# A change to a kernel

A Trainium2 kernel in raw Bass. Each change is traced through the code before it is run; then its result is given, and at the end why.

## The inputs

From the reference program:

~~~python
D_MODEL = 1024
BATCH = 1
SEQ = 512
DEPTH = 1
GDN_HEADS = 8
GDN_HEAD_DIM = 128
GDN_WIDTH = GDN_HEADS * GDN_HEAD_DIM
GDN_CHUNK = 64
CONV_K = 5
DIL_GROUPS = ((128, 1), (512, 4), (2048, 16))
DIL_N_GROUPS = 3
DIL_HEADS_PER_GROUP = 4
DIL_HEADS = DIL_N_GROUPS * DIL_HEADS_PER_GROUP
DIL_HEAD_DIM = 128
DIL_WIDTH = DIL_HEADS * DIL_HEAD_DIM
DIL_OUT_WIDTH = DIL_HEADS_PER_GROUP * DIL_HEAD_DIM
DIL_BLOCK = 64
REL_BUCKETS = 32
REL_MAX_DIST = 1024
D_FF = 4 * D_MODEL
EPS = 1e-6
NEG = -1e30
C_QA = 0
C_KA = C_QA + GDN_WIDTH
C_VA = C_KA + GDN_WIDTH
C_ZA = C_VA + GDN_WIDTH
C_AF = C_ZA + GDN_WIDTH
C_AB = C_AF + GDN_HEADS
C_BF = C_AB + GDN_HEADS
C_BB = C_BF + GDN_HEADS
C_QB = C_BB + GDN_HEADS
C_KB = C_QB + DIL_WIDTH
C_VB = C_KB + DIL_WIDTH
C_GA = C_VB + DIL_WIDTH
C_GB = C_GA + D_MODEL
IN_COLS = C_GB + D_MODEL
GRID_W = 64
HEAD_DIM = 64
RWKV_HEADS = 8
RWKV_WIDTH = RWKV_HEADS * HEAD_DIM
DECAY_RANK = 64
ICLR_RANK = 64
GATE_RANK = 128
NA_HEADS = 8
N_GROUPS = 4
def setup_inputs(seed=0):
    out = dict(first_inputs(seed))
    for name, value in second_inputs(seed + 1).items():
        if name != "x":
            out[name + "_2"] = value
    return out
def setup_inputs(seed=0):
    import zlib
    import numpy as np
    out = dict(_drawn_inputs(seed))
    spreads = {}
    factors = {'norm1_g_2': 5.305,
     'w_up_f_2': 3.574,
     'w_up_b_2': 3.596,
     'k_a_2': 2.777,
     'lnx_g_2': 64.0,
     'lnx_b_2': 64.0,
     'q_gain_2': 25.886,
     'k_gain_2': 27.119,
     'rpb_2': 31.662,
     'b_gate_2': 25.955,
     'norm2_g_2': 11.932,
     'b_router_group_2': 64.0,
     'b_router_expert_2': 28.2,
     'k_k_2': 7.341}
    for name, (base, spread) in spreads.items():
        noise = np.random.default_rng([zlib.crc32(name.encode()), seed]).standard_normal(out[name].shape)
        drawn = base * np.exp(spread * noise) if base else spread * noise
        out[name] = __import__('jax').numpy.asarray(drawn.astype(out[name].dtype))
    for name, factor in factors.items():
        out[name] = (out[name] * factor).astype(out[name].dtype)
    return out
~~~

## The kernel

This version passes the check below. Parts that the changes do not touch are left out, as marked.

~~~python
import math
from contextlib import ExitStack, contextmanager
from collections import namedtuple
import numpy as np
import concourse.bass as bass
from concourse import mybir
F32 = mybir.dt.float32
F32R = mybir.dt.float32r
ALU = mybir.AluOpType
ACT = mybir.ActivationFunctionType
AX = mybir.AxisListType.X
U32 = mybir.dt.uint32
ds = bass.ds
P = 128
T = 512
NT = T // P
D = 1024
KT = D // P
# ... lines 19 to 21 left out
GH, GD = 8, 128
C_QA, C_KA, C_VA, C_ZA, C_AB = 0, 1024, 2048, 3072, 4096
C_QB = 4128
DG, DHG = 3, 4
DW = DG * DHG * P
C_KB, C_VB = C_QB + DW, C_QB + 2 * DW
C_GA, C_GB = C_QB + 3 * DW, C_QB + 3 * DW + D
# ... lines 29 to 33 left out
N_Q, N_K, N_V = 1920, 2432, 2944
N_GA, N_GB = 3456, 4480
NAROW, NAR = 64, 8
NEXP, NGRP, DE = 32, 4, 256
# ... lines 38 to 98 left out
def bcast_rows(row, n, width, parts=P):
# ... lines 100 to 113 left out
class Phase:
# ... lines 115 to 122 left out
    def sem(self, name):
        self.used.append(self.nc.alloc_semaphore(name=f"{self.name}_{name}"))
# ... lines 125 to 127 left out
    def sb(self, name, shape, dt=F32):
        return self.ctx.enter_context(self.nc.sbuf_tensor(f"{self.name}_{name}", shape, dt))
    def banks(self, n=8):
        return [self.ctx.enter_context(self.nc.psum_tensor(f"{self.name}_bank{i}", [P, 512], F32)) for i in range(n)]
    def block(self):
        return self.ctx.enter_context(self.nc.Block())
# ... lines 134 to 140 left out
def norm_phase(nc, G, name, gain, first=None, gains=None, parts=None, early=()):
# ... lines 142 to 148 left out
        bank = ph.banks()
        block = ph.block()
# ... lines 151 to 253 left out
def attention_phase(nc, G, w_in, rel_bias, hot, band, lines_dram, early):
    W9, CH = 9, 10
    with Phase(nc, "att", "small line_mm lines_ready lines_out toep h_h h_l hi lo proj copied logits logits_taken "
# ... lines 257 to 259 left out
        hh = ph.sb("hh", [P, KT, T], F32R)
        hl = ph.sb("hl", [P, KT, T], F32R)
# ... lines 262 to 271 left out
        bank = ph.banks()
        block = ph.block()
# ... lines 274 to 281 left out
        cols = [(C_QB, C_KB)[m % 2] + (m // 2) * DHG * P if m < 6 else C_VB + (m - 6) * DHG * P for m in range(W9)]
        order = (0, 1, 6, 2, 3, 4, 7, 5, 8)
# ... lines 284 to 323 left out
        def _(pe):
            def chunk(i, c):
# ... lines 326 to 337 left out
                else:
                    pe.wait_ge(s.lo, i * W9 + W9)
                    sig = slice((c - 6) * P, (c - 5) * P)
# ... lines 341 to 343 left out
            def logits(a, tail=False):
# ... lines 345 to 359 left out
            def values(a):
# ... lines 361 to 365 left out
                for j in range(6):
                    sig, g = (j, 0) if j < 4 else (rho, j - 3)
# ... lines 368 to 519 left out
def products(pe, bank, left, right, pairs, start=True, stop=True):
    for n, (l, r) in enumerate(pairs):
        pe.matmul(bank, left(0, l), right(0, r), start=(start and n == 0), stop=False)
        pe.matmul(bank, left(0, l), right(1, r), start=False, stop=False)
        ins = pe.matmul(bank, left(1, l), right(0, r), start=False, stop=(stop and n == len(pairs) - 1))
    return ins
HB = 16
# ... lines 527 to 530 left out
def gdn_phase(nc, G, w_in, dt_row, alog_row, convw, norm_col, hh, hl, gc_dram, nt_dram, inv_dram, early, gate_cols, gates_dram, logits_back):
    with Phase(nc, "gdn", "small h_h h_l ab abs_ sc1 sc2 sc3 gd cum cums expd gt turned gts gc_out gcb hi lo proj conv sq vs zs "
# ... lines 533 to 565 left out
        low = ph.sb("low", [64, HB, HB])
        one = ph.sb("one", [64, HB, HB])
        bank = ph.banks()
        block = ph.block()
        xr, yr, hr = (a.rearrange("p a b -> p (a b)") for a in (G.X[:], G.Y[:], G.hT[:]))
        TW = xr.rearrange("p (b m n c) -> p b m n c", b=2, m=4, n=NT)
        AN, CT, BT, CN = range(4)
        NTm = yr[:, 0:2048].rearrange("p (b d n c) -> p b d n c", b=2, d=2, n=NT)
        AqT = yr[:, 2048:4096].rearrange("p (b d n c) -> p b d n c", b=2, d=2, n=NT)
        kdec = hr[:, 0:2048].rearrange("p (b d n c) -> p b d n c", b=2, d=2, n=NT)
# ... lines 576 to 582 stand in the diff
        tmp = spare[:, 384:768].rearrange("p (m t c) -> p m t c", m=6, t=NT)
        gd = spare[:, 768:832].rearrange("p (c t) -> p c t", t=NT)
        dtb, alog = spare[:, 832:848], spare[:, 848:864]
        cols = (None, C_KA, C_QA, C_VA, C_ZA)
# ... lines 587 to 595 left out
            return st if d == 0 else NT - 1 - st
# ... lines 597 to 618 stand in the diff
                if r >= nblocks:
                    return
                if r < 2:
# ... lines 622 to 629 stand in the diff
                    sp.wait_ge(s.dx, 2 * h)
# ... lines 631 to 633 left out
            def store(u):
                sp.wait_ge(s.gs, u + 1)
                sp.dma_start(gates_dram[u // 2, :, u % 2, :], gst[:]).then_inc(s.gate_out, 16)
            load(0)
# ... lines 638 to 640 left out
            sp.dma_start(na[:], norm_col).then_inc(s.small, 16)
# ... lines 642 to 651 stand in the diff
                    sp.wait_ge(s.nt, 2 * h + 2)
# ... lines 653 to 656 left out
                    sp.wait_ge(s.nt_out, 128 * (h + 1))
# ... lines 658 to 671 stand in the diff
                        sp.wait_ge(s.inv_in, 128 * h)
# ... lines 673 to 679 left out
                    for b in range(NBLK):
                        c0 = slice(b * HB, (b + 1) * HB)
# ... lines 682 to 705 stand in the diff
        @block.gpsimd
        def _(pool):
            c = Chain(pool, s.pchain)
            def lower(r):
                if r < nblocks:
                    pool.wait_ge(s.hi, r + 1)
                    pool.tensor_tensor(ws[:, r % 2, 1], raw[r], ws[:, r % 2, 0], ALU.subtract).then_inc(s.lo, 1)
            def solve(h, between=None):
                pool.wait_ge(s.nt_out, 128 * (h + 1))
                pool.tensor_tensor(NTm[:, h % 2, 0], NTm[:, h % 2, 0], NTm[:, h % 2, 1], ALU.add).then_inc(s.nadd, 1)
                X = XX[:, 0]
# ... lines 717 to 722 left out
                for j in range(1, HB - 1):
# ... lines 724 to 729 left out
                    c.link(pool.tensor_tensor(X[:, j + 1:HB, 0:j], X[:, j + 1:HB, 0:j], prod, ALU.subtract))
                pool.tensor_copy(XX[:, 1], X.rearrange("q i j -> q j i")).then_inc(s.sub, 1)
                c.clear()
            lower(0)
            pool.memset(low[:], 0.0)
            c.link(pool.memset(one[:], 0.0))
            for j in range(HB):
                if j:
                    pool.memset(low[:, j, 0:j], 1.0)
                ins = pool.memset(one[:, j, j:j + 1], 1.0)
            c.link(ins)
# ... lines 741 to 757 stand in the diff
                        pool.wait_ge(s.o, h - 1)
                    elif h == 0:
# ... lines 760 to 764 left out
                    for d in range(2):
# ... lines 766 to 784 stand in the diff
                        pool.tensor_tensor(kdec[:, h % 2, d], ktok[:], each4(sm[:, h, K_EGL, d, :]), ALU.mult).then_inc(s.kdec, 1)
        @block.tensor
# ... lines 787 to 793 stand in the diff
                for _ in range(n):
                    if not todo:
                        return
                    r, k = todo.pop(0)
                    if k == 0:
                        pe.wait_ge(s.lo, r + 1)
                        if r >= 2:
                            pe.wait_ge(*emptied(r - 2))
                    if r == 0:
                        pe.wait_ge(s.h_l, k + 1)
                    ins = products(pe, bank[r % 2][:, :], lambda part, k: ws[:, r % 2, part, k, :], lambda part, k: (hh, hl)[part][:, k, :],
                                   [(k, k)], start=(k == 0), stop=(k == KT - 1))
                    if k == KT - 1:
                        ins.then_inc(s.proj, 1)
# ... lines 808 to 920 left out
            for p in periods:
                i, h, g = stages(p)
                todo = list(project(p))
                if p == -2:
# ... lines 925 to 929 left out
                    fill(8)
                    pe.wait_ge(s.gt, 1)
                    pe.transpose(bank[4][:, 0:P], gt[:].rearrange("p h m d n -> p (h m d n)"), G.c("ident")).then_inc(s.turned, 1)
                    fill(8)
# ... lines 934 to 937 left out
# ... lines 938 to 949 stand in the diff
                if 0 <= p - 1 < GH and p != GH - 1:
                    norm(p - 1)
                fill(1 if few else 2)
                if i is not None:
                    x_mm(i, 1)
                    fill(3 if few else 6)
# ... lines 956 to 959 left out
                fill(4)
# ... lines 961 to 974 left out
        def _(act):
            c = Chain(act, s.achain)
            def higher(r):
                if r < nblocks:
                    act.wait_ge(w_ready[r % 2], 16 * (r // 2) + 16)
                    if r >= 2:
                        act.wait_ge(s.proj, r - 1)
                    act.activation(ws[:, r % 2, 0], raw[r], ACT.Copy).then_inc(s.hi, 1)
            def silu(g, b):
# ... lines 984 to 986 left out
                else:
# ... lines 988 to 998 stand in the diff
                act.activation(gst[:], bank[r % 2][:, :], ACT.Copy).then_inc(s.gs, 1)
# ... lines 1000 to 1004 left out
            for k in range(KT):
                act.activation(hh[:, k, :], G.hT[:, k, :], ACT.Copy).then_inc(s.h_h, 1)
                if k == 3:
# ... lines 1008 to 1017 stand in the diff
# ... lines 1018 to 1038 left out
                if 0 <= p - 1 < GH:
# ... lines 1040 to 1042 left out
                    act.activation(ornb[:], bank[4][:, :], ACT.Ln, bias=G.eps[:, 0:1], scale=1.0 / P).then_inc(s.orl, 1)
# ... lines 1044 to 1056 stand in the diff
                        act.wait_ge(s.kdec, 2 * h)
                    act.activation(ktok[:], four(bank[7]), ACT.Copy).then_inc(s.ktok, 1)
                    act.wait_ge(s.vtr, h + 1)
# ... lines 1060 to 1074 stand in the diff
                    take_u(i, 0)
                    take_u(i, 1)
                if p == -2:
                    act.wait_ge(s.cums, 2)
                    act.activation(smv[K_NEG], smv[K_GC], ACT.Exp).then_inc(s.expd, 1)
# ... lines 1080 to 1086 stand in the diff
                    silu(g, 1)
# ... lines 1088 to 1098 stand in the diff
                c.clear()
        @block.vector
        def _(dve):
            c = Chain(dve, s.chain)
            todo = []
            def convolve(n):
                for _ in range(n):
                    if not todo:
# ... lines 1107 to 1113 stand in the diff
                            dve.wait_ge(s.vtr, g)
# ... lines 1115 to 1132 left out
            def take_yz(i, l):
                A, C, B, N = (TW[:, i % 2, m] for m in (AN, CT, BT, CN))
# ... lines 1135 to 1137 left out
                if l < 2:
                    c.link(dve.tensor_tensor(N, N, four(bank[3]), ALU.subtract))
                    dve.tensor_tensor(A, N, over4(G.c("ma", l * P, (l + 1) * P)), ALU.mult).then_inc(s.an, 1)
                dve.tensor_tensor(C, C, four(bank[2]), ALU.subtract).then_inc(s.ct, 1)
                dve.wait_ge(s.ct, 3 * i + l + 1)
                if l == 2:
                    dve.tensor_tensor(A, C, over4(G.c("leh")), ALU.mult).then_inc(s.w0, 1)
# ... lines 1145 to 1192 left out
            for k in range(KT):
                dve.wait_ge(s.h_h, k + 1)
                dve.tensor_tensor(hl[:, k, :], G.hT[:, k, :], hh[:, k, :], ALU.subtract).then_inc(s.h_l, 1)
# ... lines 1196 to 1215 left out
            for p in periods:
                i, h, g = stages(p)
                todo = [(g, b, tap) for b in range(3) for tap in (2, 0, 1, 3, 4)] if g is not None else []
                if p == -2:
# ... lines 1220 to 1225 left out
                    dve.tensor_tensor(smv[K_EGL], tot, smv[K_GC], ALU.subtract).then_inc(s.cums, 1)
# ... lines 1227 to 1257 left out
                if i is not None:
                    take_yz(i, 2)
# ... lines 1260 to 1280 stand in the diff
        @block.sync
# ... lines 1282 to 1292 stand in the diff
                sp.dma_start(wb[:, q % 2], vb[:, :, c0]).then_inc(b_ready[q % 2], 16)
            def load_logits(q):
                if q < 2:
                    sp.sem_inc(sg_ready[q], 16)
                else:
                    sp.wait_ge(s.mixed, q - 1)
# ... lines 1299 to 1312 stand in the diff
        @block.gpsimd
        def _(pool):
            def low_a(q):
                pool.wait_ge(s.a_h, q + 1)
                pool.tensor_tensor(was[:, q % 2, 1], wa[q % 2], was[:, q % 2, 0], ALU.subtract).then_inc(s.a_l, 1)
# ... lines 1318 to 1341 stand in the diff
                    ins = products(pe, bank[2 * j][:, :], lambda part, k: was[:, j, part, k, :],
                                   lambda part, k: ol[:, k, :] if part else oh[:, k, :], [(k, k)], start=(k == 0), stop=(k == ka - 1))
                ins.then_inc(s.a_mm, 1)
                pe.wait_ge(s.b_l, q + 1)
                for k in range(kb):
                    if q == 0:
                        pe.wait_ge(s.o_l, ka + k + 1)
                    ins = products(pe, bank[2 * j + 1][:, :], lambda part, k: wbs[:, j, part, k, :],
                                   lambda part, k: ol[:, ka + k, :] if part else oh[:, ka + k, :], [(k, k)], start=(k == 0), stop=(k == kb - 1))
                ins.then_inc(s.b_mm, 1)
        @block.scalar
        def _(act):
            def high_a(q):
                act.wait_ge(a_ready[q % 2], 16 * (q // 2) + 16)
                if q >= 2:
                    act.wait_ge(s.a_mm, q - 1)
                act.activation(was[:, q % 2, 0], wa[q % 2], ACT.Copy).then_inc(s.a_h, 1)
            def high_b(q):
                act.wait_ge(b_ready[q % 2], 16 * (q // 2) + 16)
                if q >= 2:
                    act.wait_ge(s.b_mm, q - 1)
                act.activation(wbs[:, q % 2, 0], wb[:, q % 2], ACT.Copy).then_inc(s.b_h, 1)
# ... lines 1364 to 1391 stand in the diff
                high_b(q)
# ... lines 1393 to 1409 stand in the diff
                dve.tensor_tensor(G.mT[:, q, :], sg[:, j, 0, :], sg[:, j, 1, :], ALU.add).then_inc(s.mixed, 1)
def merge_phase(nc, G, name, w_a, w_b, wg_dram, cols, w_out, gate_bias, parts, gate_room, ready, rooms):
    ka, kb = w_a.shape[0] // P, w_b.shape[0] // P
    with Phase(nc, name, "o_h o_l gate_h gate_l a_h a_l b_h b_l gate_mm a_mm b_mm sig part mixed bias_in next_in") as ph:
        s = ph.s
        a_ready, b_ready, g_ready = (ph.sems(n, 2) for n in ("a_ready", "b_ready", "g_ready"))
        was = ph.sb("was", [P, 2, ka, P], F32R)
        wbs = ph.sb("wbs", [P, 2, kb, P], F32R)
        wgs = ph.sb("wgs", [P, 3, 2, KT, P], F32R)
# ... lines 1419 to 1421 left out
        bank = ph.banks()
        block = ph.block()
        va, vb, vg = (w.rearrange("(k p) c -> p k c", p=P) for w in (w_a, w_b, wg_dram))
        hh, hl = parts
        sg_room, wb_room, out_room = rooms
        xr, hr = (t[:].rearrange("p a b -> p (a b)") for t in (G.X, G.hT))
        wg = [hr[:, a * D:a * D + D].rearrange("p (k c) -> p k c", k=KT) for a in gate_room]
        wa = [hr[:, a * D:a * D + ka * P].rearrange("p (k c) -> p k c", k=ka) for a in range(4) if a not in gate_room]
        wb = xr[:, wb_room * D:wb_room * D + 2 * kb * P].rearrange("p (j k c) -> p j k c", j=2, k=kb)
        sg = xr[:, sg_room * D:(sg_room + 2) * D].rearrange("p (j n t) -> p j n t", j=2, n=2)
# ... lines 1432 to 1435 left out
        def _(sp):
            def load_gates(q):
                for n in range(2):
                    u = unit(q, n)
                    if u < 2 and ready == 0:
                        sp.sem_inc(g_ready[n], 16)
# ... lines 1442 to 1444 left out
                    sp.dma_start(wg[n], vg[:, :, cols[n] + q * P:cols[n] + (q + 1) * P]).then_inc(g_ready[n], 16)
            def load_branches(q):
                c0 = slice(q * P, (q + 1) * P)
                if q == 0 and ready:
                    sp.sem_inc(a_ready[0], 16)
                else:
                    if q >= 2:
                        sp.wait_ge(s.a_l, q - 1)
                        sp.wait_ge(s.b_l, q - 1)
                    sp.dma_start(wa[q % 2], va[:, :, c0]).then_inc(a_ready[q % 2], 16)
# ... lines 1455 to 1468 left out
            for k in range(2):
                if k:
                    sp.wait_ge(s.b_l, KT)
                sp.dma_start(G.X[:, out_room[k], :], w_out[k * P:(k + 1) * P, :]).then_inc(s.next_in, 16)
            sp.wait_ge(s.next_in, 32)
# ... lines 1474 to 1530 left out
        def _(act):
# ... lines 1532 to 1548 left out
            def split(k):
                act.activation(oh[:, k, :], branch[k], ACT.Copy).then_inc(s.o_h, 1)
            def sigmoids(q):
                if q >= 2:
                    act.wait_ge(s.mixed, q - 1)
                for n in range(2):
                    act.wait_ge(s.gate_mm, unit(q, n) + 1)
                    act.activation(sg[:, q % 2, n, :], bank[4 * (q % 2) + 2 + n][:, :], ACT.Sigmoid,
                                   bias=gb[:, q, n:n + 1] if gate_bias is not None else 0.0).then_inc(s.sig, 1)
# ... lines 1558 to 1596 left out
def out_phase(nc, G, name, w_out, rows, gain, ms, out_room, branch_gain=None, parts=None, first_up=None, rows_dram=None, router=None):
    with Phase(nc, name, "w_h w_l m_h m_l done bsq mean broot gain_in x_ready xsq xroot h_ready turned parted up_in up_h up_l "
# ... lines 1599 to 1604 left out
        bank = ph.banks()
        block = ph.block()
# ... lines 1607 to 1619 left out
        def _(sp):
            def load(k):
                if k < 2:
                    sp.sem_inc(w_ready[k], 16)
                    return
                if k >= 4:
                    sp.wait_ge(s.w_l, k - 3)
                sp.dma_start(wr[:, out_room[k % 4], :], w_out[k * P:(k + 1) * P, :]).then_inc(w_ready[k % 4], 16)
# ... lines 1628 to 1828 left out
        bank = ph.banks()
        block = ph.block()
        last = groups // 2 - 1
# ... lines 1832 to 2001 left out
def router_phase(nc, G, lg, rows, expert, place, weight, weights):
    NR, PAD, ROUND = NGRP + NEXP, 16, 8388608.0
# ... lines 2004 to 2021 left out
        bank = ph.banks(3)
        block = ph.block()
# ... lines 2024 to 2147 left out
        bank = ph.banks()
        block = ph.block()
# ... lines 2150 to 2155 left out
        order = [0, 1, 2] + [n for m in range(6) for n in (NEXP // 2 + m, 3 + 2 * m, 4 + 2 * m)]
# ... lines 2157 to 2323 left out
        block = ph.block()
# ... lines 2325 to 2364 left out
        bank = ph.banks()
        block = ph.block()
# ... lines 2367 to 2369 left out
        cols = (N_Q, N_K, N_V)
        wv = w_in.rearrange("(k p) c -> p k c", p=P)
        last = 3 * PAIR
        @block.sync
        def _(sp):
            def load(r):
                if r < 2:
                    sp.sem_inc(w_ready[r], 16)
                elif r < last:
                    sp.wait_ge(s.lo, r - 1)
                    c0 = cols[r % 3] + r // 3 * P
                    sp.dma_start(wr[:, r % 2], wv[:, :, c0:c0 + P]).then_inc(w_ready[r % 2], 16)
# ... lines 2382 to 2407 left out
            def fill(n):
                for _ in range(n):
                    if not todo:
                        return
                    i, b, k = todo.pop(0)
                    r = 3 * i + b
                    if k == 0:
                        pe.wait_ge(s.lo, r + 1)
                        if b == 0 and i:
                            pe.wait_ge(s.vtok, i)
                        elif b == 1 and i:
                            pe.wait_ge(s.lnd, 2 * i)
                        elif b == 2:
                            pe.wait_ge(s.lnd, 2 * i + 1)
                    ins = products(pe, bank[b % 2][:, :], lambda part, k: ws[:, r % 2, part, k, :], lambda part, k: (hh, hl)[part][:, k, :],
                                   [(k, k)], start=(k == 0), stop=(k == KT - 1))
                    if k == KT - 1:
                        ins.then_inc(s.proj, 1)
# ... lines 2426 to 2489 left out
            def higher(r):
                if r < last:
                    act.wait_ge(w_ready[r % 2], 16 * (r // 2) + 16)
                    if r >= 2:
                        act.wait_ge(s.proj, r - 1)
                    act.activation(ws[:, r % 2, 0], wr[:, r % 2], ACT.Copy).then_inc(s.hi, 1)
# ... lines 2496 to 2628 left out
def rwkv_phase(nc, G, w_in, A, hh, hl, ob_dram, nt_dram, inv_dram, early, gate_cols, gate_bias):
    HR, PAIR, LORA = 64, 4, 3
    with Phase(nc, "rw", "w_in small set_ spill hi lo proj mid shift th up lwa sg af cum ex sq ssq rnl rn ar bz gr_n ntm nt_out nt_in "
# ... lines 2632 to 2666 left out
        bank = ph.banks()
        block = ph.block()
# ... lines 2669 to 2691 left out
        nblocks = first_gate + 4
# ... lines 2693 to 2719 left out
            def load(q):
                if q < 2:
                    sp.sem_inc(s.w_in, 16)
                elif q < nblocks:
                    if q > 2:
                        sp.wait_ge(s.lo, q)
                    sp.dma_start(wr[:], wv[:, :, column(q):column(q) + P]).then_inc(s.w_in, 16)
# ... lines 2727 to 2773 left out
        def _(pool):
            c = Chain(pool, s.pchain)
            def lower(q):
                if q < nblocks:
                    pool.wait_ge(s.hi, q + 1)
                    pool.tensor_tensor(ws[:, q % 2, 1], raw[q] if q < 2 else wr[:], ws[:, q % 2, 0], ALU.subtract).then_inc(s.lo, 1)
# ... lines 2780 to 2790 left out
            def solve(g):
                X = XX[:, 0]
                pool.wait_ge(s.nt_in, 32 * (g + 1))
                c.link(pool.tensor_copy(M[0:64], blk[:].rearrange("q j i -> q i j")))
                if g:
                    pool.wait_ge(s.inv_out, 128 * g)
                c.link(pool.tensor_scalar(X, M[:], -1.0, None, ALU.mult))
                c.link(pool.memset(X.rearrange("q i j -> q (i j)")[:, 0:HB * HB:HB + 1], 1.0))
                for j in range(1, HB - 1):
                    n = HB - 1 - j
                    prod = outer[:, 0:n * j].rearrange("q (r c) -> q r c", c=j)
                    c.link(pool.tensor_tensor(prod, M[:, j + 1:HB, j:j + 1].to_broadcast([P, n, j]),
                                              X[:, j:j + 1, 0:j].to_broadcast([P, n, j]), ALU.mult))
                    c.link(pool.tensor_tensor(X[:, j + 1:HB, 0:j], X[:, j + 1:HB, 0:j], prod, ALU.subtract))
                pool.tensor_copy(XX[:, 1], X.rearrange("q i j -> q j i")).then_inc(s.sub, 1)
                c.clear()
# ... lines 2807 to 2845 left out
            def fill(n):
                for _ in range(n):
                    if not todo:
                        return
                    q, k = todo.pop(0)
                    if k == 0:
                        pe.wait_ge(s.lo, q + 1)
                        if q >= first_gate + 2:
                            pe.wait_ge(s.gs, q - first_gate - 1)
                        elif q >= 2:
                            pe.wait_ge(s.shift, q - 1)
                        g = (q - LORA) // 3
                        if g > 0 and (q - LORA) % 3 == 0 and q <= first_gate:
                            pe.wait_ge(s.tok, 7 * g)
                            pe.wait_ge(s.vb, g)
                    ins = products(pe, bank[q % 2][:, :], lambda part, k: ws[:, q % 2, part, k, :], lambda part, k: (hh, hl)[part][:, k, :],
                                   [(k, k)], start=(k == 0), stop=(k == KT - 1))
                    if k == KT - 1:
                        ins.then_inc(s.proj, 1)
# ... lines 2865 to 3134 left out
            def higher(q):
                if q < nblocks:
                    act.wait_ge(s.w_in, 16 * q + 16)
                    if q >= 2:
                        act.wait_ge(s.proj, q - 1)
                    act.activation(ws[:, q % 2, 0], raw[q] if q < 2 else wr[:], ACT.Copy).then_inc(s.hi, 1)
# ... lines 3141 to 3168 left out
            def gate(u):
                act.wait_ge(s.proj, first_gate + u + 1)
                act.activation(gates[:, u], bank[(first_gate + u) % 2][:, :], ACT.Sigmoid, bias=gb[:, u // 2, u % 2:u % 2 + 1]).then_inc(s.gs, 1)
# ... lines 3172 to 3274 left out
        def _(dve):
# ... lines 3276 to 3310 left out
            def scales(g):
                b = g % 2
                last = [ft[:, b, d, R_].rearrange("p (n c) -> p n c", n=NT)[:, :, (P - 1, 0)[d]:(P, 1)[d]] for d in range(2)]
# ... lines 3314 to 3497 left out
def branches(nc, G, n):
    with nc.sbuf_tensor(f"obT{n}", [P, NT, T], F32) as G.obT, nc.sbuf_tensor(f"oaT{n}", [P, KT, T], F32) as G.oaT:
        yield
def build(nc, A, out):
# ... lines 3502 to 3505 left out
    gates_dram = nc.dram_tensor("gate_logits", (KT, P, 2, T), F32, kind="Internal").ap()
# ... lines 3507 to 3512 left out
    with ExitStack() as ctx:
        G = Shared()
        G.const = ctx.enter_context(nc.sbuf_tensor("const", [P, NCONST], F32))
        G.X = ctx.enter_context(nc.sbuf_tensor("X", [P, NT, D], F32))
        G.hT = ctx.enter_context(nc.sbuf_tensor("hT", [P, KT, T], F32))
        G.c = lambda n, a=0, b=None: G.const[:, CC[n][0] + a:CC[n][0] + (CC[n][1] if b is None else b)]
        G.eps = ctx.enter_context(nc.sbuf_tensor("eps", [P, 4], F32))
        G.Y = ctx.enter_context(nc.sbuf_tensor("Y", [P, NT, D], F32))
        G.row_sums = ctx.enter_context(nc.sbuf_tensor("row_sums", [P, 6, NT], F32))
        G.mT = G.Y[:].rearrange("p t (a c) -> p (t a) c", a=2)
        room = G.Y[:].rearrange("p t d -> p (t d)")[:, 0:2048].rearrange("p (b k c) -> p b k c", b=2, k=KT)
        wi = A.w_in[0].rearrange("(k p) c -> p k c", p=P)
        def block(view, c0):
            return view[:, :, c0:c0 + P]
        logits = G.X[:].rearrange("p a b -> p (a b)")[:, 0:2 * D].rearrange("p (j n t) -> p j n t", j=2, n=2)
        def at(a):
            return G.hT[:].rearrange("p k t -> p (k t)")[:, a * D:a * D + D].rearrange("p (k c) -> p k c", k=KT)
        norm_phase(nc, G, "n1", A.ln_mix_pre, (A.x, A.const),
                   early=[(room[:, n], wi[:, :, c0:c0 + P], 0) for n, c0 in enumerate((C_QB, C_KB))])
        with nc.sbuf_tensor("obT1", [P, NT, T], F32) as G.obT:
            wab, first = gdn_early(G)
            attention_phase(nc, G, A.w_in[0], A.rel_bias, A.hot, A.band, lines_dram,
                            [(first[0], block(wi, C_KA)), (wab, wi[:, :, C_AB:C_AB + 32]), (first[1], block(wi, C_QA))])
# ... lines 3536 to 3545 stand in the diff
        with nc.sbuf_tensor("split1", [P, KT, 2, T], F32R) as ms, nc.sbuf_tensor("hh3", [P, KT, T], F32R) as hh, \
                nc.sbuf_tensor("hl3", [P, KT, T], F32R) as hl, nc.sbuf_tensor("wu", [P, KT, DE], F32) as wu:
            out_phase(nc, G, "o1", A.w_out[0], A.x[0], A.ln_mlp_pre, ms, (3, 2, 0, 1), A.ln_mix_post, (hh, hl), (wu, w1[:, :, 0:DE]))
            ffn_phase(nc, G, DF // DE, lambda g: w1[:, :, ds(g * DE, DE)], lambda g: group_of(w2, g), hh, hl, wu, ms, gains,
                      (A.ln_mlp_post, A.norm1_g))
        w_in2 = A.w_in_2[0]
        wi2 = w_in2.rearrange("(k p) c -> p k c", p=P)
        with branches(nc, G, 2):
            with nc.sbuf_tensor("hh2", [P, KT, T], F32R) as hh, nc.sbuf_tensor("hl2", [P, KT, T], F32R) as hl:
                norm_phase(nc, G, "n3", None, None, gains, (hh, hl),
                           [(room[:, n], wi2[:, :, c0:c0 + P], 0) for n, c0 in enumerate((N_Q, N_K))])
# ... lines 3557 to 3562 left out
        logits = ctx.enter_context(nc.sbuf_tensor("logits", [P, NT, NGRP + NEXP], F32))
        with nc.sbuf_tensor("split2", [P, KT, 2, T], F32R) as ms:
# ... lines 3565 to 3598 left out
~~~

## The check

Each version is built for the chip and then run in the instruction-level simulator with its race detector on. The run must end, and the outputs must be finite and agree with the reference within bounds. A version can fail by a data race, a semaphore race, a deadlock, NaN or inf, wrong values, a read of memory that it has not written, or a refusal by the build. The simulator fills memory that was never written with NaN and refuses most reads of bytes that still belong to an earlier tile.

## Change 1, to the kernel above

~~~diff
--- before.py
+++ after.py
@@ -576,7 +576,7 @@
         qe = hr[:, 2048:4096].rearrange("p (b d t) -> p b d t", b=2, d=2)
         spare = Xs[:].rearrange("p d n c -> p (d n c)")
         wab, first = gdn_early(G)
-        units = 2 * KT - 2
+        units = 2 * KT
         nblocks = 4 * GH + units
         raw = [first[0], first[1]] + [wr[:, r % 2] for r in range(2, nblocks)]
         ab = spare[:, 256:384].rearrange("p (t c) -> p t c", t=NT)
@@ -597,22 +597,21 @@
         def stages(p):
             return [h if 0 <= h < GH else None for h in (p, p + 1, p + 2)]
         periods = range(-2, GH + 1)
-        def place_of(r):
-            return ((r + 1) // 5, (r + 1) % 5) if r < 5 * GH - 1 else (GH, 0)
-        def unit_of(r):
-            return (r + 1) // 5 - 1 if r < 5 * GH - 1 else r - (4 * GH)
-        def block_of(u):
-            return 5 * u + 4 if u < GH - 1 else 4 * GH + u
+        gates_in = [()] + [range(a, z) for a, z in ((0, 1), (1, 4), (4, 5), (5, 6), (6, 7), (7, 8), (8, 9), (9, 12), (12, 14), (14, 16))]
+        order = []
+        begun = []
+        for g in range(GH + 3):
+            begun.append(len(order))
+            order += [(g, 0, u) for u in gates_in[g]]
+            if g < GH:
+                order += [(g, b, None) for b in range(1, 5)]
+        begun.append(len(order))
+        number = {(g, b) if b else u: r for r, (g, b, u) in enumerate(order)}
         def emptied(r):
-            g, b = place_of(r)
+            g, b, u = order[r]
             if b == 0:
-                return s.gs, unit_of(r) + 1
+                return s.gs, u + 1
             return (s.zs, g + 1) if b == 4 else (s.conv, 3 * g + b)
-        def blocks(p):
-            g = p + 2
-            if g < GH:
-                return range(max(0, 5 * g - 1), 5 * g + 4)
-            return range(5 * GH - 1, 5 * GH + 2) if p == GH - 2 else range(5 * GH + 2, nblocks) if p == GH - 1 else range(0)
         @block.sync
         def _(sp):
             def load(r):
@@ -622,8 +621,8 @@
                     sp.sem_inc(w_ready[r], 16)
                     return
                 sp.wait_ge(s.lo, r - 1)
-                g, b = place_of(r)
-                c0 = cols[b] + g * P if b else gate_cols[unit_of(r) % 2] + unit_of(r) // 2 * P
+                g, b, u = order[r]
+                c0 = cols[b] + g * P if b else gate_cols[u % 2] + u // 2 * P
                 sp.dma_start(raw[r], wv[:, :, c0:c0 + P]).then_inc(w_ready[r % 2], 16)
             def decay_rows(h):
                 if h:
@@ -642,10 +641,16 @@
             load(1)
             for p in periods:
                 i, h, g = stages(p)
+                k0 = number[g, 1] if g is not None else number[GH + 1]
+                if p == 0:
+                    load(k0)
+                    store(1)
+                    load(k0 + 1)
+                    store(2)
                 if g is not None:
-                    load(5 * g + 2)
+                    load(k0 + 2)
                 elif p == GH - 2:
-                    load(5 * GH + 2)
+                    load(k0 + 3)
                 if h is not None:
                     if h + 1 < GH:
                         decay_rows(h + 1)
@@ -658,14 +663,14 @@
                     sp.dma_start(blk[0:32].rearrange("q j i -> q (j i)"), nt_back[0]).then_inc(s.nt_in, 16)
                     sp.dma_start(M[32:64].rearrange("q j i -> q (j i)"), nt_back[1]).then_inc(s.nt_in, 16)
                 if g is not None:
-                    load(5 * g + 3)
+                    load(k0 + 3)
                     if g:
-                        store(g - 1)
-                    load(5 * g + 4)
+                        store(gates_in[g][-1])
+                    load(k0 + 4)
                 elif p == GH - 2:
-                    load(5 * GH + 3)
-                    store(GH - 1)
-                    store(GH)
+                    load(k0 + 4)
+                    store(GH + 1)
+                    store(GH + 2)
                 if h is not None:
                     sp.wait_ge(s.sub, h + 1)
                     if h:
@@ -682,24 +687,24 @@
                         dst = TW[c0, h % 2].rearrange("p m n c -> p (m n) c")
                         sp.dma_start(dst[:, :, c0], inv_rows[(b % 2) * 4 + b // 2]).then_inc(s.inv_in, 16)
                 if g is not None:
-                    load(5 * g + 5)
+                    load(k0 + 5)
                     if g == 0:
                         sp.wait_ge(s.gts, 1)
                         sp.dma_start(gc_dram, gts[:]).then_inc(s.gc_out, 16)
                         sp.wait_ge(s.gc_out, 16)
                         decay_rows(0)
-                    load(5 * g + 6)
+                    load(k0 + 6)
                 elif p == GH - 2:
-                    store(GH + 1)
-                    load(5 * GH + 4)
-                    load(5 * GH + 5)
+                    store(GH + 3)
+                    load(k0 + 5)
+                    load(k0 + 6)
             sp.wait_ge(s.o, GH - 1)
             for dst, view in early:
                 sp.dma_start(dst, view).then_inc(s.gate_in, 16)
             sp.wait_ge(s.gate_out, 16 * 4)
             for dst, q in logits_back:
                 sp.dma_start(dst, gates_dram[q]).then_inc(s.gate_in, 16)
-            for u in range(GH + 2, units):
+            for u in range(GH + 4, units):
                 store(u)
             sp.wait_ge(s.gate_in, 16 * (len(early) + len(logits_back)))
             sp.wait_ge(s.gate_out, 16 * units)
@@ -741,17 +746,21 @@
             c.clear()
             for p in periods:
                 i, h, g = stages(p)
+                k0 = number[g, 1] if g is not None else number[GH + 1]
+                if p == 0:
+                    lower(k0 - 2)
+                    lower(k0 - 1)
                 if i is not None:
                     pool.wait_ge(s.inv_in, 128 * (i + 1))
                     pool.tensor_tensor(TW[:, i % 2, CN], TW[:, i % 2, CN], TW[:, i % 2, AN], ALU.add)
                     pool.tensor_tensor(TW[:, i % 2, CT], TW[:, i % 2, CT], TW[:, i % 2, BT], ALU.add).then_inc(s.init, 1)
                 if g is not None:
-                    lower(5 * g if g else 1)
+                    lower(k0 if g else 1)
                 elif p == GH - 2:
-                    lower(5 * GH)
+                    lower(k0 + 1)
                 elif p == GH - 1:
-                    lower(5 * GH + 4)
-                    lower(5 * GH + 5)
+                    lower(nblocks - 2)
+                    lower(nblocks - 1)
                 if h is not None:
                     if h >= 2:
                         pool.wait_ge(s.u, 8 * (h - 1))
@@ -766,19 +775,19 @@
                         pool.tensor_tensor(qe[:, h % 2, d], qT[:], gcB[:, 1, d], ALU.mult).then_inc(s.qe, 1)
                 if g is not None:
                     if g:
-                        lower(5 * g + 1)
-                    lower(5 * g + 2)
+                        lower(k0 + 1)
+                    lower(k0 + 2)
                 elif p == GH - 2:
-                    lower(5 * GH + 1)
+                    lower(k0 + 2)
                 if h is not None:
-                    solve(h, 5 * g + 3 if h == 0 else None)
+                    solve(h, k0 + 3 if h == 0 else None)
                 if g is not None:
                     if h != 0:
-                        lower(5 * g + 3)
-                    lower(5 * g + 4)
+                        lower(k0 + 3)
+                    lower(k0 + 4)
                 elif p == GH - 2:
-                    lower(5 * GH + 2)
-                    lower(5 * GH + 3)
+                    lower(k0 + 3)
+                    lower(k0 + 4)
                 if h is not None:
                     pool.wait_ge(s.ktok, h + 1)
                     for d in range(2):
@@ -787,7 +796,7 @@
         def _(pe):
             todo = []
             def project(p):
-                for r in blocks(p):
+                for r in range(begun[p + 2], begun[p + 3]):
                     for k in range(KT):
                         yield r, k
             def fill(n):
@@ -938,12 +947,16 @@
                 if p == GH - 1:
                     norm(p - 1)
                     fill(10)
+                elif p == GH:
+                    fill(6)
+                elif p == 0:
+                    fill(16)
                 if i is not None:
                     x_mm(i, 0)
                     fill(2)
                     yz_mm(i, 0)
                     fill(1 if few else 2)
-                else:
+                elif p < 0:
                     fill(6)
                 if h is not None:
                     gram_kk(h)
@@ -988,11 +1001,11 @@
                     c.link(act.activation(cv[:, b, :], cv[:, b, :], ACT.Silu))
                     act.activation(sq[:, b, :], cv[:, b, :], ACT.Square).then_inc(s.sq, 1)
             def silu_z(g):
-                r = 5 * g + 3
+                r = number[g, 4]
                 act.wait_ge(s.proj, r + 1)
                 act.activation(G.oaT[:, g, :], bank[r % 2][:, :], ACT.Silu).then_inc(s.zs, 1)
             def gate(u):
-                r = block_of(u)
+                r = number[u]
                 act.wait_ge(s.proj, r + 1)
                 if u:
                     act.wait_ge(s.gate_out, 16 * u)
@@ -1008,10 +1021,13 @@
                     higher(0)
             for p in periods:
                 i, h, g = stages(p)
-                if g is not None:
-                    higher(5 * g if g else 1)
+                k0 = number[g, 1] if g is not None else number[GH + 1]
+                if p == 0:
+                    higher(k0 - 2)
+                elif g is not None:
+                    higher(k0 if g else 1)
                 elif p == GH - 2:
-                    higher(5 * GH)
+                    higher(k0 + 1)
                 if p == -2:
                     act.preload_act_table_set("natural_log_exp_and_others")
                     act.wait_ge(s.abs_, 1)
@@ -1044,13 +1060,21 @@
                     act.wait_ge(s.orl, p)
                     act.activation(ornb[:], ornb[:], ACT.Exp, scale=-0.5).then_inc(s.orn, 1)
                 if g is not None:
+                    if p == 0:
+                        gate(1)
+                        higher(k0 - 1)
+                        gate(2)
+                        higher(k0)
                     if g:
-                        gate(g - 1)
-                        higher(5 * g + 1)
-                    higher(5 * g + 2)
+                        gate(gates_in[g][-1])
+                        higher(k0 + 1)
+                    higher(k0 + 2)
                 elif p == GH - 2:
-                    gate(GH - 1)
-                    higher(5 * GH + 1)
+                    gate(GH + 1)
+                    higher(k0 + 2)
+                elif p == GH:
+                    gate(GH + 6)
+                    gate(GH + 7)
                 if h is not None:
                     act.wait_ge(s.ktr, h + 1)
                     if h:
@@ -1060,15 +1084,13 @@
                     act.activation(vtok[:, h % 2], four(bank[7]), ACT.Copy).then_inc(s.vtok, 1)
                 if g is not None:
                     silu(g, 0)
-                    higher(5 * g + 3)
+                    higher(k0 + 3)
                 if p == GH - 2:
-                    gate(GH)
-                    higher(5 * GH + 2)
+                    gate(GH + 2)
+                    higher(k0 + 3)
                 if p == GH - 1:
-                    gate(GH + 2)
-                    higher(5 * GH + 4)
-                    gate(GH + 3)
-                    higher(5 * GH + 5)
+                    gate(GH + 4)
+                    higher(nblocks - 2)
                     take_u(i, 0)
                     take_u(i, 1)
                 elif i is not None:
@@ -1080,7 +1102,7 @@
                     act.activation(smv[K_EGL], smv[K_EGL], ACT.Exp)
                     act.activation(smv[K_ESUM], smv[K_ESUM], ACT.Exp).then_inc(s.expd, 1)
                 if g is not None:
-                    higher(5 * g + 4)
+                    higher(k0 + 4)
                 if i is not None:
                     take_u(i, 2)
                 if g is not None:
@@ -1088,11 +1110,11 @@
                 if i is not None:
                     take_u(i, 3)
                 if p == GH - 2:
-                    gate(GH + 1)
-                    higher(5 * GH + 3)
+                    gate(GH + 3)
+                    higher(k0 + 4)
                 if p == GH - 1:
-                    gate(GH + 4)
                     gate(GH + 5)
+                    higher(nblocks - 1)
                 if g is not None:
                     silu(g, 2)
                     silu_z(g)
@@ -1107,7 +1129,7 @@
                         return
                     g, b, tap = todo.pop(0)
                     w = cw[:, g, 5 * taps[b] + tap:5 * taps[b] + tap + 1]
-                    r = 5 * g + b
+                    r = number[g, b + 1]
                     if tap == 2:
                         dve.wait_ge(s.proj, r + 1)
                         if b == 2 and g:
@@ -1260,21 +1282,18 @@
                     chain(i)
                 convolve(10)
                 c.clear()
-def merge_from_logits(nc, G, name, w_a, w_b, gate_view, w_out, parts, gates_dram, wg, wa, sg, wb_room, out_room):
+def merge_from_logits(nc, G, name, w_a, w_b, w_out, gates_dram, wa, sg, wb_room, out_room):
     ka, kb = w_a.shape[0] // P, w_b.shape[0] // P
-    last = KT - 1
-    with Phase(nc, name, "o_h o_l gate_h first_l second_l gate_in a_h a_l b_h b_l gate_mm a_mm b_mm sig part mixed next_in") as ph:
+    with Phase(nc, name, "o_h o_l a_h first_l a_l b_h b_l a_mm b_mm sig part mixed next_in") as ph:
         s = ph.s
         a_ready, b_ready, sg_ready = (ph.sems(n, 2) for n in ("a_ready", "b_ready", "sg_ready"))
         was = ph.sb("was", [P, 2, 2, ka, P], F32R)
         wbs = ph.sb("wbs", [P, 2, 2, kb, P], F32R)
-        wgs = ph.sb("wgs", [P, 2, 2, KT, P], F32R)
         oh = ph.sb("oh", [P, ka + kb, T], F32R)
         ol = ph.sb("ol", [P, ka + kb, T], F32R)
         bank = ph.banks()
         block = ph.block()
         va, vb = (w.rearrange("(k p) c -> p k c", p=P) for w in (w_a, w_b))
-        hh, hl = parts
         xr = G.X[:].rearrange("p a b -> p (a b)")
         wb = xr[:, wb_room * D:wb_room * D + 2 * kb * P].rearrange("p (j k c) -> p j k c", j=2, k=kb)
         branch = [G.oaT[:, k, :] for k in range(ka)] + [G.obT[:, k, :] for k in range(kb)]
@@ -1282,11 +1301,13 @@
         def _(sp):
             def load_branches(q):
                 c0 = slice(q * P, (q + 1) * P)
-                if q == 0:
-                    sp.sem_inc(a_ready[0], 16)
+                if q < 2:
+                    sp.sem_inc(a_ready[q], 16)
                 else:
-                    if q >= 2:
-                        sp.wait_ge(s.a_l, q - 1)
+                    if q == 2:
+                        sp.wait_ge(s.first_l, 1)
+                    else:
+                        sp.wait_ge(s.a_l, q - 2)
                     sp.dma_start(wa[q % 2], va[:, :, c0]).then_inc(a_ready[q % 2], 16)
                 if q >= 2:
                     sp.wait_ge(s.b_l, q - 1)
@@ -1299,14 +1320,12 @@
                     sp.dma_start(sg[:, q % 2], gates_dram[q]).then_inc(sg_ready[q % 2], 16)
             load_logits(0)
             load_logits(1)
-            sp.dma_start(wg[1], gate_view).then_inc(s.gate_in, 16)
             load_branches(0)
             load_branches(1)
             sp.dma_start(G.X[:, out_room[0], :], w_out[0:P, :]).then_inc(s.next_in, 16)
             for q in range(2, KT):
                 load_branches(q)
-                if q < last:
-                    load_logits(q)
+                load_logits(q)
             sp.wait_ge(s.b_l, KT)
             sp.dma_start(G.X[:, out_room[1], :], w_out[P:2 * P, :]).then_inc(s.next_in, 16)
             sp.wait_ge(s.next_in, 32)
@@ -1318,24 +1337,20 @@
             def low_b(q):
                 pool.wait_ge(s.b_h, q + 1)
                 pool.tensor_tensor(wbs[:, q % 2, 1], wb[:, q % 2], wbs[:, q % 2, 0], ALU.subtract).then_inc(s.b_l, 1)
-            low_a(0)
-            pool.wait_ge(s.gate_h, 2)
-            pool.tensor_tensor(wgs[:, 1, 1], wg[1], wgs[:, 1, 0], ALU.subtract).then_inc(s.second_l, 1)
             low_b(0)
             for q in range(1, KT):
                 low_a(q)
                 low_b(q)
         @block.tensor
         def _(pe):
-            for n, low in enumerate((s.first_l, s.second_l)):
-                pe.wait_ge(low, 1)
-                products(pe, bank[6 + n][:, :], lambda part, k: wgs[:, n, part, k, :],
-                         lambda part, k: (hh, hl)[part][:, k, :], [(k, k) for k in range(KT)]).then_inc(s.gate_mm, 1)
             for q in range(KT):
                 j = q % 2
                 if q >= 2:
                     pe.wait_ge(s.mixed, q - 1)
-                pe.wait_ge(s.a_l, q + 1)
+                if q:
+                    pe.wait_ge(s.a_l, q)
+                else:
+                    pe.wait_ge(s.first_l, 1)
                 for k in range(ka):
                     if q == 0:
                         pe.wait_ge(s.o_l, k + 1)
@@ -1364,28 +1379,18 @@
             def split(k):
                 act.activation(oh[:, k, :], branch[k], ACT.Copy).then_inc(s.o_h, 1)
             def sigmoids(q):
-                if q < last:
-                    act.wait_ge(sg_ready[q % 2], 16 * (q // 2) + 16)
-                    act.activation(sg[:, q % 2], sg[:, q % 2], ACT.Sigmoid).then_inc(s.sig, 1)
-                    return
-                act.wait_ge(s.mixed, q - 1)
-                for n in range(2):
-                    act.wait_ge(s.gate_mm, n + 1)
-                    act.activation(sg[:, q % 2, n, :], bank[6 + n][:, :], ACT.Sigmoid).then_inc(s.sig, 1)
-            act.activation(wgs[:, 0, 0], wg[0], ACT.Copy).then_inc(s.gate_h, 1)
+                act.wait_ge(sg_ready[q % 2], 16 * (q // 2) + 16)
+                act.activation(sg[:, q % 2], sg[:, q % 2], ACT.Sigmoid).then_inc(s.sig, 1)
+            split(0)
             high_a(0)
-            split(0)
-            split(1)
-            act.wait_ge(s.gate_in, 16)
-            act.activation(wgs[:, 1, 0], wg[1], ACT.Copy).then_inc(s.gate_h, 1)
-            for k in range(2, 6):
+            for k in range(1, 6):
                 split(k)
             high_b(0)
             for k in range(6, ka + kb):
                 split(k)
-            sigmoids(0)
             high_a(1)
             high_b(1)
+            sigmoids(0)
             sigmoids(1)
             for q in range(2, KT):
                 high_a(q)
@@ -1393,17 +1398,16 @@
                 sigmoids(q)
         @block.vector
         def _(dve):
-            dve.wait_ge(s.gate_h, 1)
-            dve.tensor_tensor(wgs[:, 0, 1], wg[0], wgs[:, 0, 0], ALU.subtract).then_inc(s.first_l, 1)
             for k in range(ka + kb):
+                if k == 1:
+                    dve.wait_ge(s.a_h, 1)
+                    dve.tensor_tensor(was[:, 0, 1], wa[0], was[:, 0, 0], ALU.subtract).then_inc(s.first_l, 1)
                 dve.wait_ge(s.o_h, k + 1)
                 dve.tensor_tensor(ol[:, k, :], branch[k], oh[:, k, :], ALU.subtract).then_inc(s.o_l, 1)
             for q in range(KT):
                 j = q % 2
                 dve.wait_ge(s.sig, q + 1)
                 for n, done in enumerate((s.a_mm, s.b_mm)):
-                    if q == last:
-                        dve.wait_ge(s.sig, q + n + 1)
                     dve.wait_ge(done, q + 1)
                     dve.tensor_tensor(sg[:, j, n, :], sg[:, j, n, :], bank[2 * j + n][:, :], ALU.mult).then_inc(s.part, 1)
                 dve.wait_ge(s.part, 2 * q + 2)
@@ -3536,10 +3540,9 @@
             with nc.sbuf_tensor("oaT1", [P, KT, T], F32) as G.oaT, nc.sbuf_tensor("hh1", [P, KT, T], F32R) as hh, \
                     nc.sbuf_tensor("hl1", [P, KT, T], F32R) as hl:
                 gdn_phase(nc, G, A.w_in[0], A.dt, A.alog, A.convw, A.norm_a, hh, hl, gc_dram, nt_dram, inv_dram,
-                          [(at(0), A.w_branch_a[0].rearrange("(k p) c -> p k c", p=P)[:, :, 0:P]), (at(2), block(wi, C_GA + (KT - 1) * P))],
+                          [(at(0), A.w_branch_a[0].rearrange("(k p) c -> p k c", p=P)[:, :, 0:P]), (at(2), A.w_branch_a[0].rearrange("(k p) c -> p k c", p=P)[:, :, P:2 * P])],
                           (C_GA, C_GB), gates_dram, [(logits[:, q], q) for q in range(2)])
-                merge_from_logits(nc, G, "m1", A.w_branch_a[0], A.w_branch_b[0], block(wi, C_GB + (KT - 1) * P), A.w_out[0], (hh, hl), gates_dram,
-                                  [at(2), at(1)], [at(0), at(3)], logits, 2, (3, 2))
+                merge_from_logits(nc, G, "m1", A.w_branch_a[0], A.w_branch_b[0], A.w_out[0], gates_dram, [at(0), at(2)], logits, 2, (3, 2))
         w1 = A.w_ff1[0].rearrange("(k p) c -> p k c", p=P)
         w2 = A.w_ff2[0].rearrange("(g f p) d -> g p f d", f=2, p=P)
         gains = G.hT[:].rearrange("p (a k) t -> p a (k t)", a=4)[:, 2:4]
~~~

### Trace

1. Hunks in order.
 - `units` goes from 14 to 16, so `nblocks` is 48.
 - `order`, `begun` and `number` replace the `5g+b` arithmetic, and `emptied` reads `order`.
 - sp: loads and stores of gates are renumbered.
 - Pool: `lower`; PE: `project` and `fill`; ACT: `higher` and `gate`; DVE: `r`.
 - merge: `wgs`, `gate_h`, `second_l`, `gate_in` and `gate_mm` go. `wa` becomes `[at(0), at(2)]`, both preloaded. `low_a(0)` moves to DVE as `first_l`. Every logit now comes from `gates_dram`.
 - build: the second early DMA brings block 1 of `w_branch_a`.

2. The table by hand. g=0: r0-3. g=1: r4=u0, r5-8. g=2: r9-11=u1-3, r12-15. g=3: r16=u4, r17-20. g=4 starts at 21, g=5 at 26, g=6 at 31, g=7 at 36 (u8, then r37-40). g=8: r41-43=u9-11. g=9: r44-45=u12-13. g=10: r46-47=u14-15. `begun[11]` is 48. `k0` is 0, 5, 12, 17, 22, 27, 32, 37, then `number[9]`=41. Keys are tuples or ints, so none collide.

3. Is each block loaded once and in order? Up front 0, 1. p=-2: 2-6. p=-1: 7, 8, 9, 10, 11. p=0: 12, 13, 14, 15, 16, 17, 18. p=1: 19-23. p=5: 39-43. p=6: `load(k0 + 3)`=44, 45, 46, 47. Stores: 0 at p=-1; 1, 2, 3 at p=0; one per period to 8 at p=5; 9, 10, 11 at p=6; then `range(GH + 4, units)`=12-15. Complete and ordered.

4. ACT `higher`: 0; then 1, 2, 3, 4; p=-1 gives 5-9; p=0 gives 10, 11, 12, 13, 14, 15, 16; p=5 gives 37-41; p=6 gives 42-45; p=7 gives 46, 47. Gates: 0 at p=-1; 1, 2, 3 at p=0; 4 to 8; 9, 10, 11 at p=6; 12, 13 at p=7; 14, 15 at p=8. Pool `lower`: 0; 1-4; 5-9, with 8 passed as `between`; 10-16; up to 41 at p=5; 42-45; 46, 47. Monotone, so `s.hi`, `s.lo` and `s.gs` count as their waits assume.

5. Can p=0 lock? PE's `fill(16)` does r9 and r10. r9 needs `lo`>=10 (end of p=-1) and `emptied(7)`, conv 6. r10 needs `lower(10)`, at Pool's head of p=0 after `higher(10)`, and `zs` 2. `gate(1)` needs proj 10 and `gate_out` 16. sp: `load(12)` waits `lo` 11, `store(1)` waits `gs` 2, `load(13)` waits `lo` 12, which is `lower(11)`, before Pool's `inv_in` wait. `gate(2)` needs proj 11 and store 1. `higher(12)` needs proj 11 and w_ready from `load(12)`. `gate(3)` needs r11, which then takes the fills that old r9 took. No cycle.

6. Slot reuse. `load(r)` waits `lo`>=r-1, so block r-2 has been split in `wr[r%2]`. `higher(r)` waits proj r-1, so `ws[r%2]` is free. PE's bank `r % 2` waits `emptied(r - 2)`: r12 waits `gs` 3 (u2), r13 waits `gs` 4 (u3), r46 waits `gs` 13, r47 waits `gs` 14. DVE's `number[g, b + 1]` and ACT's `number[g, 4]` match these. Banks 0 and 1 are kept apart by waits, as the Trainium skill's PSUM page requires per bank and quadrant.

7. p=6: sp `load(45)` needs `lower(43)`, before `solve(7)`. `store(10)` needs `gate(10)`, after `silu`'s place and with no sp dependence later than that store. `store(11)` needs `gate(11)`, after `take_u(6, 3)`. `load(46)` needs `lower(44)`, whose `higher(44)` follows `gate(10)`; `load(47)` needs `lower(45)`, whose `higher(45)` follows `gate(11)` with r43. They follow one another. At p=7 `gate(12)` needs `gate_out` 192, store 11, already issued. `gate(13)` needs store 12, which sp issues after `s.o`>=7 and the early DMAs; r44 and r45 need 16 fills and the printed ones give 10+2+1+1+3+4=21 at least.

8. Does PE finish r46-47 at p=8? Printed fills give 6, 1 or 2, and 4: at most 12 of 16. `gate(15)` waits proj 48. Lines 956-959 and 961-974 are left out. The passing p=-1 needs 40, while its printed fills reach about 12, and p=-2 needs 32 against 16 printed in its own branch, so unseen fills complete the list there, with `i` absent in both. Whether they run with h and i both absent at p=8 cannot be read. The suspicion stays small.

9. Early data. `at(0)`=hr[0:1024] is kdec b=0, `at(2)`=hr[2048:3072] is qe b=0, both last used by h=6; `s.o`>=7 covers it. `logits` lies over TW b=0, same guard. `logits_back` reads q 0 and 1, units 0-3; `gate_out`>=64 means those stores landed, because each `gate(u)` waits `16 * u` before `gst` is rewritten, so stores never overlap. The DMA page's warning on shared semaphores is met by that chain. The final `gate_out`>=256 covers q=7.

10. Merge, `wa`. `a_ready[0]` and `[1]` are raised by `sem_inc` for data that gdn waited for. `high_a(0)` raises `a_h`; DVE at k=1 waits `a_h` 1 and raises `first_l`; ACT issues `split(0)`, `high_a(0)`, so no cycle. `low_a(1)` now makes `a_l` 1: PE at q waits `a_l`>=q, correct. `load_branches(2)` waits `first_l`, whose chain covers both readers of `wa[0]`; q=3 waits `a_l`>=1, `low_a(1)`; q=7 waits 5, `low_a(5)`. Pool's later `low_a(2)` write of `was[:, 0, 1]` follows `high_a(2)`, which waits `a_mm` 1.

11. Merge, logits. `load_logits(q)` waits `mixed`>=q-1, so slot q%2 was read by DVE. `sigmoids(7)` waits `sg_ready[1]`>=64: increments at q=1, 3, 5, 7 give 64. `sig` is one per q, so DVE's `q + 1` holds and the removed `q + n + 1` has no case left. ACT reaches `sigmoids(0)` after `high_b(1)`, which needs only `b_ready[1]`. sp `load_branches(3)` needs `mixed` 1 first, free of ACT's q=3 work. Banks 6 and 7 are unused now.

12. Operands: DVE subtracts SBUF F32 and F32R into `was`, the form Pool used; SBUF use falls by `wgs`. No new buffer is read before its write: `wa[1]` comes from the early DMA, `gates_dram[7]` from stores 14 and 15.

13. Forecast: no ordering fault follows from the printed lines. The riskiest new access is the reading of `wa[1]` from `at(2)`, closed by `sp.wait_ge(s.gate_in, 16 * (len(early) + len(logits_back)))`. The residue is the unseen fill at p=8, which would mean a deadlock. A pass is expected.

Verdict before the run: it passes the check (chance of passing: 81 in 100).

### Result

The version passed the check. It also gave the right result on a Trainium2 chip.

## Why change 1 passed

A near version failed with a semaphore race:

~~~text
SemaphoreRace: Pool (I-7648) increments semaphore 103:m1_a_l from 1 to 2 and is not ordered after SP (I-7605)'s wait for it >= 1, which can be met by DVE (I-8078) (incremented it to 1) and also by this update: on hardware the wait may pass after either.
~~~

From that version to this one:

~~~diff
--- before.py
+++ after.py
@@ -1285,5 +1285,5 @@
 def merge_from_logits(nc, G, name, w_a, w_b, w_out, gates_dram, wa, sg, wb_room, out_room):
     ka, kb = w_a.shape[0] // P, w_b.shape[0] // P
-    with Phase(nc, name, "o_h o_l a_h a_l b_h b_l a_mm b_mm sig part mixed next_in") as ph:
+    with Phase(nc, name, "o_h o_l a_h first_l a_l b_h b_l a_mm b_mm sig part mixed next_in") as ph:
         s = ph.s
         a_ready, b_ready, sg_ready = (ph.sems(n, 2) for n in ("a_ready", "b_ready", "sg_ready"))
@@ -1305,5 +1305,8 @@
                     sp.sem_inc(a_ready[q], 16)
                 else:
-                    sp.wait_ge(s.a_l, q - 1)
+                    if q == 2:
+                        sp.wait_ge(s.first_l, 1)
+                    else:
+                        sp.wait_ge(s.a_l, q - 2)
                     sp.dma_start(wa[q % 2], va[:, :, c0]).then_inc(a_ready[q % 2], 16)
                 if q >= 2:
@@ -1345,5 +1348,8 @@
                 if q >= 2:
                     pe.wait_ge(s.mixed, q - 1)
-                pe.wait_ge(s.a_l, q + 1)
+                if q:
+                    pe.wait_ge(s.a_l, q)
+                else:
+                    pe.wait_ge(s.first_l, 1)
                 for k in range(ka):
                     if q == 0:
@@ -1396,5 +1402,5 @@
                 if k == 1:
                     dve.wait_ge(s.a_h, 1)
-                    dve.tensor_tensor(was[:, 0, 1], wa[0], was[:, 0, 0], ALU.subtract).then_inc(s.a_l, 1)
+                    dve.tensor_tensor(was[:, 0, 1], wa[0], was[:, 0, 0], ALU.subtract).then_inc(s.first_l, 1)
                 dve.wait_ge(s.o_h, k + 1)
                 dve.tensor_tensor(ol[:, k, :], branch[k], oh[:, k, :], ALU.subtract).then_inc(s.o_l, 1)
~~~

The easiest place to break is the split of block 0 of `wa`, which moves from Pool (`low_a(0)`) to DVE while Pool keeps blocks 1 to 7.

In the near version both engines raised one semaphore: DVE's subtract ended in `.then_inc(s.a_l, 1)` and Pool's `low_a(1)` did too. Up to there Pool waits only for `pool.wait_ge(s.b_h, q + 1)` in `low_b(0)` and `pool.wait_ge(s.a_h, q + 1)`, both ACT's work, so nothing puts it after DVE. SP's wait is `sp.wait_ge(s.a_l, q - 1)` at q = 2, its only wait on `a_l` that wants 1. The message says DVE's step to 1 or Pool's update can meet it. Pool first would let SP load block 2 over `wa[0]` while DVE may still read it. By the same counts PE's q = 0 wait for 1 could pass before `was[:, 0, 1]` is written (not run).

The passing version ends DVE's subtract in `.then_inc(s.first_l, 1)`. PE at q = 0 and SP at q = 2 wait for `first_l` 1. Only Pool then raises `a_l`: `low_a(q)` makes it q, PE waits q, and SP waits q - 2 from q = 3. The rule, from the message: where one engine's increment is to meet a wait, another engine's increment that can also meet it must be ordered after that wait or after the increments that the wait counts. In the earlier kernel Pool alone raised `a_l`.

The trace in hindsight. The forecast was right. Step 10 decided the merge: it paired `first_l` with block 0 and recounted `a_l` as 1 after `low_a(1)` and 5 at q = 7, both correct. It did not ask which engines can raise each semaphore, which is what the near version got wrong, and step 13 named the read of `wa[1]` as riskiest instead.



Step 8 rested on left-out lines: the printed fills at p = 8 give at most 12 of the 16 needed. The pass settles that the rest is issued and no deadlock follows. Step 9's use of `s.o` for h = 6 rested on an increment that is not printed; the run reported no race there.

To carry over. When one item of a counted sequence moves to another engine, check that no wait on the old semaphore can be met by increments of both engines that nothing orders; here a separate semaphore for the moved item, with the remaining counts shifted by one, kept it right.
